# A change to a kernel

A Trainium2 kernel in Tile for eight cores. Each change is traced through the code before it is run; then its result is given, and at the end why.

## The inputs

From the reference program:

~~~python
D_MODEL = 1024
BATCH = 1
SEQ = 512
DEPTH = 2
GRID_W = 64
CTX_LEN = 256
HEAD_DIM = 64
NA_HEADS = 6
NA_WIN_R = 8
NA_WIN_C = 16
SG_GROUPS = 4
SG_CHUNK = 128
GQA_Q_HEADS = 6
GQA_KV_HEADS = 2
Q_BLOCK = 128
ROPE_THETA = 10000.0
D_A = NA_HEADS * HEAD_DIM
D_B = SG_GROUPS * HEAD_DIM
D_C = GQA_Q_HEADS * HEAD_DIM
D_MIX = D_A + D_B + D_C
D_KV_C = GQA_KV_HEADS * HEAD_DIM
IN_SIZES = (D_A, D_A, D_A, 2 * D_B, D_C, D_KV_C, D_KV_C)
D_IN = 3 * D_A + 2 * D_B + D_C + 2 * D_KV_C
D_FF = int(math.ceil(8 * D_MODEL / 3 / 256)) * 256
N_MOD = 6
ALPHA = (2 * DEPTH) ** 0.25
BETA = (8 * DEPTH) ** -0.25
LN_EPS = 1e-6
kernel_name = "hybrid_na_sgmlp_gqa_deepnorm_prefix"
_drawn_inputs = setup_float32
def setup_float32(seed: int = 0) -> dict:
    key = jax.random.key(0)
    ks = jax.random.split(key, 24)
    n = jax.random.normal
    f = jnp.float32
    return {
        "x": n(ks[0], (BATCH, SEQ, D_MODEL), f),
        "c": n(ks[1], (BATCH, D_MODEL), f),
        "ctx": n(ks[2], (BATCH, CTX_LEN, D_MODEL), f),
        "c_ctx": n(ks[3], (D_MODEL,), f),
        "w_mod": n(ks[4], (DEPTH, D_MODEL, N_MOD * D_MODEL), f) * (0.5 * D_MODEL ** -0.5),
        "b_mod": n(ks[5], (DEPTH, N_MOD * D_MODEL), f) * 0.02,
        "w_in": n(ks[6], (DEPTH, D_MODEL, D_IN), f) * D_MODEL ** -0.5,
        "rpb": n(ks[7], (DEPTH, NA_HEADS, 2 * NA_WIN_R - 1, 2 * NA_WIN_C - 1), f) * 0.02,
        "w_s": n(ks[8], (DEPTH, SG_GROUPS, SG_CHUNK, SG_CHUNK), f) * SG_CHUNK ** -0.5,
        "b_s": n(ks[9], (DEPTH, SG_GROUPS, SG_CHUNK), f) * 0.02,
        "g_sgu": 1.0 + 0.02 * n(ks[10], (DEPTH, D_B), f),
        "g_q": 1.0 + 0.02 * n(ks[11], (DEPTH, HEAD_DIM), f),
        "g_k": 1.0 + 0.02 * n(ks[12], (DEPTH, HEAD_DIM), f),
        "g_out": 1.0 + 0.02 * n(ks[13], (DEPTH, D_MIX), f),
        "w_o": n(ks[14], (DEPTH, D_MIX, D_MODEL), f) * (D_MIX ** -0.5 * BETA),
        "ln1_g": 1.0 + 0.02 * n(ks[15], (DEPTH, D_MODEL), f),
        "ln1_b": 0.02 * n(ks[16], (DEPTH, D_MODEL), f),
        "w_ffn_in": n(ks[17], (DEPTH, D_MODEL, 2 * D_FF), f) * D_MODEL ** -0.5,
        "w_ffn_out": n(ks[18], (DEPTH, D_FF, D_MODEL), f) * (D_FF ** -0.5 * BETA),
        "ln2_g": 1.0 + 0.02 * n(ks[19], (DEPTH, D_MODEL), f),
        "ln2_b": 0.02 * n(ks[20], (DEPTH, D_MODEL), f),
    }
def setup_float32(seed=0):
    import zlib
    import numpy as np
    out = dict(_drawn_inputs(seed))
    spreads = {}
    factors = {'b_mod': 3.26, 'rpb': 8.0, 'b_s': 8.0, 'g_sgu': 8.0, 'g_q': 8.0, 'g_k': 8.0, 'g_out': 8.0}
    for name, (base, spread) in spreads.items():
        noise = np.random.default_rng([zlib.crc32(name.encode()), seed]).standard_normal(out[name].shape)
        drawn = base * np.exp(spread * noise) if base else spread * noise
        out[name] = jnp.asarray(drawn.astype(out[name].dtype))
    for name, factor in factors.items():
        out[name] = (out[name] * factor).astype(out[name].dtype)
    return out
def setup_inputs():
    return {k: jnp.asarray(v).astype(jnp.bfloat16) for k, v in setup_float32(0).items()}
~~~

## The kernel

This version passes the check below. Parts that the changes do not touch are left out, as marked.

~~~python
import contextlib
import numpy as np
import concourse.bass as bass
from concourse import mybir
BF = mybir.dt.bfloat16
H = mybir.dt.float16
F32 = mybir.dt.float32
ALU = mybir.AluOpType
ACT = mybir.ActivationFunctionType
AX = mybir.AxisListType
G8 = [list(range(8))]
EPS = 1e-6
ALPHA = 4 ** 0.25
NEG = -1.0e30
NL = 2
DFF = 2816
FS = DFF // 8
# ... lines 18 to 49 left out
def kernel(tc, ins, outs):
    nc = tc.nc
    mm = nc.tensor.matmul
    tp = nc.tensor.transpose
    V, A, P, D = nc.vector, nc.scalar, nc.gpsimd, nc.sync
    out = outs[0]
    Jn, maskn, CSn = const_tables()
    J_d = nc.inline_tensor(np_bf16(Jn), name="J_d")
    mask_d = nc.inline_tensor(np_bf16(maskn), name="mask_d")
    CS_d = nc.inline_tensor(CSn, name="CS_d")
    id_d = nc.inline_tensor(np_bf16(np.eye(128)), name="id_d")
    pid = nc.sync.partition_id()
# ... lines 62 to 70 left out
    ):
        def bank2(name):
            return psS.tile([128, 2, 512], F32, tag="S", name=name)
        def bank1(name, dt=F32):
            return psB.tile([128, 512 if dt == F32 else 1024], dt, tag="B", name=name)
        stack.enter_context(tc.manual_schedule(engines={mybir.EngineType.PE, mybir.EngineType.SP}))
        A.preload_act_table_set("natural_log_exp_and_others")
        def gather(parts, stream=None):
            trig = []
            with tc.collective(replica_groups=G8, shared_outs=[p[0] for p in parts], sems=len(parts),
                               stream=stream) as cc:
                incs = []
                for (dst, src, pat), sem in zip(parts, cc.sems):
                    if pat is None:
                        incs.append(cc.remote_dma_broadcast_einops(dst, src, remote_sem=sem,
                                                                   rearrange="R P S F -> S P R F"))
                    else:
                        incs.append(cc.remote_dma_broadcast_einops(dst, src, remote_sem=sem, repeat=pat))
                    trig.append(cc.last_trigger)
                for (dst, src, pat), sem, inc in zip(parts, cc.sems, incs):
                    cc.wait_inc(sem, inc, acquire=[dst])
            return trig
        def after(dma, trig):
            tc.add_manual_dep(dma.ins, trig.ins.name, SYNC, reason="weights stream behind the exchange")
        ident = cst.tile([128, 128], BF, name="ident")
        crow = cst.tile([16, 128], BF, name="crow")
        D.dma_start(out=crow[0:8, :], in_=ins["c"][0].rearrange("(k p) -> k p", p=128))
        D.dma_start(out=crow[8:16, :], in_=ins["c_ctx"].rearrange("(k p) -> k p", p=128))
        D.dma_start(out=ident[:], in_=id_d[:, :])
        wm = {}
        def load_wm(l, j):
            t = wts.tile([128, 8, 256], BF, name=f"wm{l}{j}", tag="wm", bufs=2)
            wm[l, j] = t
            return D.dma_start(
                out=t[:],
                in_=ins["w_mod"][l, :, bass.ds(pid * 256 + j * 2048, 256)].rearrange("(k p) c -> p k c", p=128))
        xtok = act.tile([96, 1024], BF, name="xtok", tag="big", bufs=5)
# ... lines 108 to 136 stand in the diff
        identh = cst.tile([128, 128], H, name="identh")
        V.tensor_copy(identh[:], ident[:])
        ones = cst.tile([128, 128], BF, name="ones")
        V.memset(ones[:], 1.0 / 1024)
        onesf = cst.tile([128, 128], F32, name="onesf")
        V.memset(onesf[:], 1.0 / 1024)
        epsc = cst.tile([128, 1], F32, name="epsc")
        V.memset(epsc[:], EPS)
        th = wk.tile([16, 2, 128], F32, tag="fa", bufs=2, name="th")
        csil = cst.tile([16, 128], H, name="csil")
        def sigmoid(dst, src, tmp, scale=1.0):
# ... lines 148 to 164 left out
        modg = {}
        def mod_blocks(name, blocks):
# ... lines 167 to 174 left out
            snd = cst.tile([128, nb * 2, 2], F32, name=f"ms{name}")
            for bi, (l, j) in enumerate(blocks):
                c0 = l * 6 + j * 2
                V.tensor_tensor(snd[:, bi * 2:bi * 2 + 2, :], pv[:, bi * 2:bi * 2 + 2, :],
                                bcol[:, c0:c0 + 2].unsqueeze(2).to_broadcast([128, 2, 2]), op=ALU.add)
            rcv = cst.tile([128, 8, nb * 4], F32, name=f"mr{name}")
            tr = gather([(rcv[:], snd[:].rearrange("p a v -> p (a v)"), "R p f -> S p R f")])
            for bi, (l, j) in enumerate(blocks):
                m = cst.tile([128, 2, 2, 8], F32, name=f"mv{l}{j}")
# ... lines 184 to 207 stand in the diff
            with nc.allow_non_contiguous_dma(reason="small bias load"):
# ... lines 209 to 218 stand in the diff
                A.activation(sq[:, hf * 4:hf * 4 + 4, 0:n], u[:, hf * 4:hf * 4 + 4, :], ACT.Square)
            yield
            st = bank1(f"st{name}")
            sv = st[:, 0:2 * n].rearrange("p (a t) -> p a t", a=2)
            for k in range(8):
# ... lines 224 to 237 stand in the diff
            dv = d[:, :, 0:n]
            V.tensor_tensor(dv, u, mb[:, 0:n].unsqueeze(1).to_broadcast([128, 8, n]), op=ALU.subtract)
            V.tensor_tensor(dv, dv, rs[:, 0:n].unsqueeze(1).to_broadcast([128, 8, n]), op=ALU.mult)
            box.append(dv)
        def postnorm_gen(dst, xin, ypsum, gE, n, ig, l, name):
            u = wk.tile([128, 8, n], H, tag=f"u{n}", name=f"u{name}")
            for (k0, k1, yv) in ypsum:
                tmp = wk.tile([128, 8, n], H, tag=f"pn{n}", name=f"pn{name}{k0}")
                V.tensor_tensor(tmp[:, k0:k1, 0:n], yv, gE[:, k0:k1], op=ALU.mult)
# ... lines 247 to 253 left out
        def wset(l, ig, name):
            W = act.tile([128, 3, 8, 128], BF, tag="W", bufs=2, name=f"W{name}")
            t = wk.tile([128, 5, 8], F32, tag="wt", name=f"wt{name}")
            g, b = vcol[:, ig, l, :], vcol[:, ig + 1, l, :]
            c = cst.tile([128, 5], F32, name=f"wc{name}")
            ps = bank1(f"pw{name}")
            def mean(i, j):
                red = wk.tile([128, 5], F32, tag="wr", name=f"wr{name}{i}")
                V.tensor_reduce(red[:, i:j], t[:, i:j, :], axis=AX.X, op=ALU.add)
                mm(ps[:, i:j], lhsT=onesf[:], rhs=red[:, i:j], start=True, stop=True)
                V.tensor_copy(c[:, i:j], ps[:, i:j])
            V.tensor_copy(t[:, 0, :], b)
            mean(0, 1)
            V.tensor_scalar(t[:, 0, :], b, c[:, 0:1], None, op0=ALU.subtract)
            V.tensor_copy(t[:, 1, :], g)
            V.tensor_tensor(t[:, 2, :], g, g, op=ALU.mult)
            V.tensor_tensor(t[:, 3, :], g, t[:, 0, :], op=ALU.mult)
            V.tensor_tensor(t[:, 4, :], t[:, 0, :], t[:, 0, :], op=ALU.mult)
            mean(1, 5)
            V.tensor_scalar(c[:, 4:5], c[:, 4:5], EPS, None, op0=ALU.add)
# ... lines 274 to 280 stand in the diff
            u = wk.tile([128, 8, n], H, tag=f"u{n}", name=f"u{name}")
            sq = wk.tile([128, 8, n], BF, tag=f"sq{n}", name=f"sq{name}")
            for (k0, k1, yv) in ypsum:
                tmp = wk.tile([128, 8, n], H, tag=f"pn{n}", name=f"pn{name}{k0}")
                V.tensor_tensor(tmp[:, k0:k1, 0:n], yv, gE[:, k0:k1], op=ALU.mult)
                V.scalar_tensor_tensor(u[:, k0:k1, 0:n], xin[:, k0:k1, :], ALPHA, tmp[:, k0:k1, 0:n],
# ... lines 287 to 340 stand in the diff
            for g in gs:
                while step(g):
                    pass
        h = act.tile([128, 8, 96], H, tag="h", bufs=2, name="h0")
# ... lines 345 to 352 left out
        V.tensor_scalar(xh0[:], xtok[:], bag[:, 0:1], bag[:, 3:4], op0=ALU.subtract, op1=ALU.mult)
        pxh = bank1("pxh", H)
        for k in range(8):
            tp(pxh[:, k * 96:(k + 1) * 96], xh0[:, k * 128:(k + 1) * 128], identh[0:96, 0:96])
        px = bank1("px", BF)
        for k in range(8):
            tp(px[:, k * 96:(k + 1) * 96], xtok[:, k * 128:(k + 1) * 128], ident[0:96, 0:96])
        xT = act.tile([128, 8, 96], H, tag="xT", bufs=2, name="xT0")
        A.copy(xT[:].rearrange("p k t -> p (k t)"), px[:, 0:768])
# ... lines 362 to 372 stand in the diff
                    V.tensor_scalar(h[:, k, a:b], xhT[:, k, a:b], sc_, sh_, op0=ALU.mult, op1=ALU.add)
        ropeC, ropeS = [], []
        def rope_tables(l, e):
            rc = cst.tile([96, 8, 64], F32, name=f"rc{l}")
            rsn = cst.tile([96, 8, 64], F32, name=f"rsn{l}")
# ... lines 378 to 387 left out
            ropeC.append(rc)
            ropeS.append(rsn)
# ... lines 390 to 392 left out
        P.memset(bdx[:], 0.0)
        P.memset(bdc[:], 0.0)
        pc = [act.tile([128, 8, 96], H, name=f"pc{i}") for i in range(3)]
        for t in pc:
# ... lines 397 to 407 stand in the diff
            pr_ = slice(p0, p1)
            if l not in gk:
                gk[l] = act.tile([128, 8, 4, 96], H, name=f"gk{l}", tag="gk")
# ... lines 411 to 426 stand in the diff
                sh[l] = (wk.tile([96, 8, 64], H, tag="qr", name=f"qr{name}"),
                         wk.tile([96, 776], H, tag="vs", name=f"vs{name}"))
            qr, vs = sh[l]
            def rope(src, h0, h1, dsts):
                nh = h1 - h0
                qk = wk.tile([96, 384], F32, tag="rB", bufs=2, name=f"qk{name}{h0}")
                A.copy(qk[pr_, 0:nh * 64], src)
                sq = wk.tile([96, 384], F32, tag="rB", bufs=2, name=f"qsq{name}{h0}")
                A.activation(sq[pr_, 0:nh * 64], src, ACT.Square)
# ... lines 436 to 440 left out
                t1 = wk.tile([96, 384], F32, tag="rA", bufs=2, name=f"t1{name}{h0}")
                t2 = wk.tile([96, 384], F32, tag="rA", bufs=2, name=f"t2{name}{h0}")
                V.tensor_tensor(t1[pr_, 0:nh * 64], qk[pr_, 0:nh * 64],
                                ropeC[l][pr_, h0:h1, :].rearrange("p h c -> p (h c)"), op=ALU.mult)
                for s in range(2):
                    q5 = qk[pr_, 0:nh * 64].rearrange("p (h a s f) -> p (h a) s f", a=2, s=2, f=16)
                    t5 = t2[pr_, 0:nh * 64].rearrange("p (h a s f) -> p (h a) s f", a=2, s=2, f=16)
                    r5 = ropeS[l][pr_, h0:h1, :].rearrange("p h (a s f) -> p (h a) s f", a=2, s=2)
                    V.tensor_tensor(t5[:, :, s, :], q5[:, :, 1 - s, :], r5[:, :, s, :], op=ALU.mult)
                V.tensor_tensor(t1[pr_, 0:nh * 64], t1[pr_, 0:nh * 64], t2[pr_, 0:nh * 64], op=ALU.add)
                for a, b, dst in dsts:
# ... lines 452 to 457 stand in the diff
            for k in range(8):
                mm(pvv[pr_, 0:384], lhsT=hh[:, k, :], rhs=w[:, k, 768:1152], start=(k == 0), stop=(k == 7), **tpos)
            A.copy(vaug[pr_, 6:8, 0:64], pkv[pr_, 128:256].rearrange("p (h c) -> p h c", c=64))
            A.copy(vaug[pr_, 0:6, 0:64], pvv[pr_, 0:384].rearrange("p (h c) -> p h c", c=64))
            pkt = bank1(f"pkt{name}", H)
            tp(pkt[:, 0:n], qr[pr_, 6:8, :].rearrange("p a c -> p (a c)"), identh[pr_, pr_])
            V.tensor_copy(kT[:, 3, 0:n], pkt[:, 0:n])
            if n == 96:
                kp = (gk[l][:].rearrange("p r a t -> p r (a t)"), kT[:].rearrange("p a t -> p (a t)"), "R p f -> S p R f")
# ... lines 467 to 472 left out
        def project_q(l, p0, p1, name, qr, rope):
# ... lines 474 to 476 left out
            hh = h[:, :, p0:p1]
# ... lines 478 to 504 left out
        def project_z(l, p0, p1, name, vs):
# ... lines 506 to 508 left out
            hh = h[:, :, p0:p1]
# ... lines 510 to 537 left out
        def load_wo(l):
            wo[l] = wts.tile([128, 8, 1024], BF, name=f"wo{l}", tag="wo")
            return D.dma_start(out=wo[l][:], in_=ins["w_o"][l].rearrange("(k p) n -> p k n", p=128))
        def load_ffn(l):
            wfi[l] = wts.tile([128, 2, 8, FS], BF, name=f"wfi{l}", tag="wfi")
            fv = ins["w_ffn_in"][l].rearrange("(k p) n -> p k n", p=128)
            ds = [D.dma_start(out=wfi[l][:, s], in_=fv[:, :, bass.ds(pid * FS + s * DFF, FS)]) for s in range(2)]
            wfo[l] = wts.tile([128, 3, 1024], BF, name=f"wfo{l}", tag="wfo")
            ds.append(D.dma_start(out=wfo[l][:, 0:2, :],
                                  in_=ins["w_ffn_out"][l, 0:256, :].rearrange("(k p) n -> p k n", p=128)))
# ... lines 548 to 557 stand in the diff
            for d_ in wm_c:
                after(d_, trig[1])
        vcol = cst.tile([128, 5, NL, 8], F32, name="vcol")
        def cols():
            pvv_ = bank1("pvv_", BF)
            tp(pvv_[:, 0:80], vrow[:], ident[0:80, 0:80])
            V.tensor_copy(vcol[:].rearrange("p a l k -> p (a l k)"), pvv_[:, 0:80])
        biasb, wsx, wsc = [], [], []
        def bias_setup(l):
            pr_ = bank1(f"prr{l}", BF)
            tp(pr_[0:62, 0:24], rr[:, l, :], ident[0:24, 0:24])
            rT = cst.tile([62, 24], BF, name=f"rT{l}")
            V.tensor_copy(rT[:], pr_[0:62, 0:24])
            bb = cst.tile([128, 3, 8, 64], BF, name=f"bias{l}", tag="bias")
            for q in range(2):
                pbk = bank2(f"pbk{l}{q}")
                for ci in range(32):
                    cp = q * 32 + ci
                    mm(pbk[:, ci // 16, (ci % 16) * 24:(ci % 16) * 24 + 24],
                       lhsT=Jt[:, 63 - cp:127 - cp, :].rearrange("p x h -> p (x h)"), rhs=rT[:], start=True, stop=True)
                for b in range(2):
                    c0 = q * 32 + b * 16
                    V.tensor_tensor(
                        bb[:].rearrange("p a i c -> p (a i) c")[:, :, c0:c0 + 16],
                        pbk[:, b, 0:384].rearrange("p (c a) -> p a c", a=24),
                        maskt[:, c0:c0 + 16].unsqueeze(1).to_broadcast([128, 24, 16]), op=ALU.add)
            biasb.append(bb)
            wx = cst.tile([64, 2, 4, 64], BF, name=f"wsx{l}", tag="wsx")
            pwx = bank1(f"pwx{l}")
            pw = pwx[0:64, 0:512].rearrange("q (h g p) -> q h g p", h=2, g=4)
            for hf in range(2):
                for g in range(4):
                    mm(pw[:, hf, g, :], lhsT=wsr[0:64, l, g, hf * 64:hf * 64 + 64], rhs=ident[0:64, 0:64],
                       start=True, stop=True)
            V.tensor_copy(wx[:], pw)
            wsx.append(wx)
            if l == 0:
                wc = cst.tile([96, 4, 4, 32], BF, name=f"wsc{l}")
                pwc = bank1(f"pwc{l}")
                pw = pwc[64:96, 0:512].rearrange("q (h g p) -> q h g p", h=4, g=4)
                for qd in range(4):
                    for g in range(4):
                        mm(pw[:, qd, g, :], lhsT=wsr[64:96, l, g, qd * 32:qd * 32 + 32], rhs=ident[64:96, 64:96],
# ... lines 601 to 610 stand in the diff
                mm(ob, lhsT=PT[:, r, q0:q0 + qs[0]:qs[1]] if qs[1] > 1 else PT[:, r, q0:q0 + qs[0]],
                   rhs=gvt[l][:, r, vc0:vc0 + 65], start=(r == 0), stop=(r == 7), **tpos)
        def heads_of(u):
            return [(hf, 2 * u + hf if u < 3 else 6 + hf * 3 + (u - 3)) for hf in range(2)]
        def finish_heads(on, O, rows, c0, name):
            n = rows.stop - rows.start
            rden = wk.tile([96, 6], F32, tag="rden", bufs=2, name=f"rden{name}")
# ... lines 618 to 629 left out
        def attention_x(l, on, hooks):
            rows = slice(0, 64)
            Pms, PTs, Os = {}, {}, {}
            def scores(u):
                ks = u if u < 3 else 3
# ... lines 635 to 710 left out
        def spatial(l, on, rows):
            n = rows.stop - rows.start
            pmx = bank1(f"pmx{l}{rows.start}")
            if rows.start == 0:
                vx = wk.tile([64, 2, 256], H, tag="vx", name=f"vx{l}")
                V.tensor_copy(vx[:], gvt[l][0:64, bass.ds((pidv // 2) * 2, 2), 520:776])
                for g in range(4):
                    for hf in range(2):
                        mm(pmx[0:64, g * 64:g * 64 + 64], lhsT=wsx[l][:, hf, g, :], rhs=vx[:, hf, g * 64:g * 64 + 64],
                           start=(hf == 0), stop=(hf == 1))
            else:
                vcx = wk.tile([96, 4, 256], H, tag="vx", name=f"vcx{l}")
                V.tensor_copy(vcx[64:96], gvt[l][64:96, bass.ds((pidv // 4) * 4, 4), 520:776])
                for g in range(4):
                    for qd in range(4):
                        mm(pmx[64:96, g * 64:g * 64 + 64], lhsT=wsc[l][64:96, qd, g, :],
                           rhs=vcx[64:96, qd, g * 64:g * 64 + 64],
                           start=(qd == 0), stop=(qd == 3), tile_position=(64, 64))
            ms = wk.tile([96, 256], F32, tag="z", name=f"mixs{l}{rows.start}")
            V.tensor_tensor(ms[rows].rearrange("p (g c) -> p g c", c=64),
                            pmx[rows, 0:256].rearrange("p (g c) -> p g c", c=64),
                            bsr[rows, l, :].unsqueeze(2).to_broadcast([n, 4, 64]), op=ALU.add)
            V.tensor_tensor(on[rows, 384:640], ms[rows], z2s[l][rows, 0:256], op=ALU.mult)
            group_norm(on, rows, 384, 256, f"s{l}{rows.start}")
        def merge_gen(l, on, rows, xin, dst, ws, box, name):
            n = rows.stop - rows.start
            v = rows.start // 64
            poT = bank1(f"poT{name}", H) if v == 0 else psS.tile([128, 2, 1024], H, tag="S", name=f"poT{name}")[:, 0]
            oT = wk.tile([128, 8, 64], H, tag="oT", name=f"oT{name}")
            if v == 0:
                py = [bank1(f"py{name}{b}") for b in range(2)]
            else:
                pyt = bank2(f"py{name}")
                py = [pyt[:, b] for b in range(2)]
            for ka, kb in ((0, 5), (5, 8)):
                for k in range(ka, kb):
                    tp(poT[:, k * n:(k + 1) * n], on[rows, k * 128:(k + 1) * 128], identh[rows, rows])
                V.tensor_tensor(oT[:, ka:kb, 0:n], poT[:, ka * n:kb * n].rearrange("p (k t) -> p k t", t=n),
                                vcol[:, 0, l, ka:kb].unsqueeze(2).to_broadcast([128, kb - ka, n]), op=ALU.mult)
                yield
            for d in range(8):
                for k in range(8):
                    mm(py[d // 4][:, (d % 4) * n:(d % 4) * n + n], lhsT=wo[l][:, k, d * 128:(d + 1) * 128],
# ... lines 754 to 760 stand in the diff
                t = act.tile([128, 8, 8, 32], H, tag="big", bufs=5, name=f"hall{name}{i}")
                tiles.append(t)
                parts.append((t[:].rearrange("p r k t -> p r (k t)"), h2[:, i].rearrange("p k t -> p (k t)"),
                              "R p f -> S p R f"))
            box.append((tiles, gather(parts, stream="h")))
        yrs, tr_y = {}, {}
        def ffn_in(l, hall, f, gT, name):
            m = FT[f]
            ab = bank1(f"ab{name}{f}")
# ... lines 770 to 779 left out
        def ffn_out(l, gT, name):
            ys = act.tile([128, 8, 8, 32], H, tag="big", bufs=5, name=f"ys{name}")
            for d2 in range(4):
# ... lines 783 to 789 left out
                src = py[:].rearrange("p (d s t) -> p s d t", d=2, s=8)
# ... lines 791 to 796 left out
        def ffn_stream(l, items):
# ... lines 798 to 808 left out
            yield from ffn_out(l, *prev)
        def post_gen(l, i, dst, x1, name, hdst=None):
            sl = slice(i * 32, i * 32 + 32)
            ps = bank1(f"ysum{name}")
            for r in range(8):
                mm(ps[:, 0:256], lhsT=identh[:], rhs=yrs[name][:, r, :], start=(r == 0), stop=(r == 7))
            yv = [(0, 8, ps[:, 0:256].rearrange("p (k t) -> p k t", k=8))]
# ... lines 816 to 841 stand in the diff
        def hall_c():
            drain(C)
            return hc[0][0][0]
        xN = act.tile([128, 8, 96], H, tag="xT", bufs=2, name="xT1")
        h1 = act.tile([128, 8, 96], H, tag="h", bufs=2, name="h1")
        F = ffn_stream(0, [("a0", lambda: hx[0][0][0]), ("b0", lambda: hx[0][0][1]), ("c0", hall_c)])
# ... lines 848 to 852 left out
        after(load_wm(1, 2), hx[0][1][1])
        go(F, C, F, C, F, C)
        go(F, C, F)
        mod_blocks("d", [(1, 2)])
# ... lines 857 to 863 stand in the diff
        for d_ in load_win(1, [(0, 384), (1664, 2048), (1152, 1664)]) + [load_wo(1)]:
            after(d_, tr_y["b0"][0])
        go(F)
        drain(Pa)
        Pb = post_gen(0, 1, xN, x1, "b0", h1)
        go(Pb, F, Pb, F)
        drain(F)
        for d_ in load_ffn(1):
            after(d_, tr_y["c0"][0])
        drain(Pb)
        bias_setup(1)
        h = h1
        Pc = post_gen(0, 2, xN, x1, "c0", h1)
        go(Pc)
        pjx = project_kv(1, 0, 64, "x1")
        drain(Pc)
        project_kv(1, 64, 96, "c1")
        project_q(1, 0, 64, "x1", pjx[0], pjx[1])
        on2 = act.tile([96, 1024], H, name="on2", tag="ons")
# ... lines 883 to 889 stand in the diff
        def final(i, nm):
            sl = slice(i * 32, i * 32 + 32)
            yield from post_gen(1, i, xF, x2, nm)
            yield
            pf = bank1(f"pfin{i}", H)
            for k in range(8):
                tp(pf[0:32, k * 128:(k + 1) * 128], xF[:, k, sl], identh[:])
            fin = act.tile([32, 1024], BF, name=f"fin{i}", tag="big", bufs=5)
# ... lines 898 to 904 left out
        drain(F, Pa, final(1, "b1"))
~~~

## The check

Each version is built for the chip and then run in the instruction-level simulator with its race detector on. The run must end, and the outputs must be finite and agree with the reference within bounds. A version can fail by a data race, a semaphore race, a deadlock, NaN or inf, wrong values, a read of memory that it has not written, or a refusal by the build. The simulator fills memory that was never written with NaN and refuses most reads of bytes that still belong to an earlier tile. Tile gives a tile its slot at its first write; tiles of one tag take their slots in the order in which the code first writes them, while other ready work may be reordered; a deadlock over slots is found when the kernel is built.

## Change 1, to the kernel above

~~~diff
--- before.py
+++ after.py
@@ -108,29 +108,40 @@
         D.dma_start(out=xtok[0:64, :], in_=ins["x"][0])
         D.dma_start(out=xtok[64:96, :], in_=ins["ctx"][0])
         brow = [cst.tile([2, 128], BF, name="brow0"), cst.tile([10, 128], BF, name="brow1")]
-        def load_brow(lj):
-            dst = brow[0][:] if lj == 0 else brow[1][2 * lj - 2:2 * lj, :]
-            return D.dma_start(out=dst, in_=ins["b_mod"][lj // 3, bass.ds(pid * 256 + (lj % 3) * 2048, 256)].rearrange(
-                "(t p) -> t p", p=128))
-        load_brow(0)
+        def load_brow(l):
+            ds = []
+            for j in range(3):
+                lj = l * 3 + j
+                dst = brow[0][:] if lj == 0 else brow[1][2 * lj - 2:2 * lj, :]
+                if lj:
+                    ds.append(D.dma_start(out=dst, in_=ins["b_mod"][l, bass.ds(pid * 256 + j * 2048, 256)].rearrange(
+                        "(t p) -> t p", p=128)))
+            return ds
+        D.dma_start(out=brow[0][:], in_=ins["b_mod"][0, bass.ds(pid * 256, 256)].rearrange("(t p) -> t p", p=128))
         load_wm(0, 0)
+        Jt = cst.tile([62, 128, 2], BF, name="Jt")
+        D.dma_start(out=Jt[:], in_=J_d[:, :, :])
+        maskt = cst.tile([128, 64], BF, name="maskt")
+        D.dma_start(out=maskt[:], in_=mask_d[:, :])
+        rr = cst.tile([24, NL, 62], BF, name="rr")
+        def load_rr(l):
+            return [D.dma_start(out=rr[pr * 8:(pr + 1) * 8, l, :].rearrange("i (h d) -> i h d", h=2),
+                                in_=ins["rpb"][l, 2 * pr:2 * pr + 2, bass.ds(7 - pid, 8), :].rearrange("h i d -> i h d"))
+                    for pr in range(3)]
+        load_rr(0)
         win = {}
         def load_win(l, pieces):
             if l not in win:
                 win[l] = wts.tile([128, 8, 2304], BF, name=f"win{l}", tag="win")
             wv = ins["w_in"][l].rearrange("(k p) n -> p k n", p=128)
             return [D.dma_start(out=win[l][:, :, a:b], in_=wv[:, :, a:b]) for a, b in pieces]
-        load_win(0, [(384, 768)])
+        load_win(0, [(2048, 2304)])
         CSt = cst.tile([96, 2, 64], F32, name="CSt")
         D.dma_start(out=CSt[:], in_=CS_d[bass.ds(pid, 1), :, :, :].rearrange("a p s f -> (a p) s f"))
         gqk = cst.tile([96, 2, NL, 64], BF, name="gqk")
         gsg = cst.tile([96, NL, 256], BF, name="gsg")
         for i, nm in enumerate(("g_q", "g_k")):
             D.dma_start(out=gqk[:, i], in_=ins[nm][:, :].unsqueeze(0).broadcast_to([96, NL, 64]))
-        D.dma_start(out=gsg[:], in_=ins["g_sgu"][:, :].unsqueeze(0).broadcast_to([96, NL, 256]))
-        Jt = cst.tile([62, 128, 2], BF, name="Jt")
-        maskt = cst.tile([128, 64], BF, name="maskt")
-        rr = cst.tile([24, NL, 62], BF, name="rr")
         wsr = cst.tile([96, NL, 4, 128], BF, name="wsr")
         bsr = cst.tile([96, NL, 4], BF, name="bsr")
         vrow = cst.tile([80, 128], BF, name="vrow")
@@ -184,24 +195,22 @@
                 src = rcv[:, :, bi * 4:(bi + 1) * 4].rearrange("p r (t v) -> p r t v", v=2)
                 for half in range(2):
                     for v in range(2):
-                        V.tensor_copy(m[:, half, v, :].rearrange("p (r t) -> p r t", t=2), src[:, half * 4:half * 4 + 4, :, v])
+                        plus1 = 1.0 if (j, half) in ((0, 1), (2, 0)) else 0.0
+                        V.tensor_scalar(m[:, half, v, :].rearrange("p (r t) -> p r t", t=2),
+                                        src[:, half * 4:half * 4 + 4, :, v], plus1, None, op0=ALU.add)
                 modg[l, j] = m
             return tr
+        def mraw(l, which, v):
+            return modg[l, which // 2][:, which % 2, v, :]
         def mcol(l, which, v, n):
             return modg[l, which // 2][:, which % 2, v, :].unsqueeze(2).to_broadcast([128, 8, n])
         tr_a = mod_blocks("a", [(0, 0)])
-        for d_ in load_win(0, [(2048, 2304), (768, 1152), (0, 384)]):
+        for d_ in load_win(0, [(384, 768), (768, 1152), (0, 384), (1664, 2048)]):
             after(d_, tr_a[0])
-        D.dma_start(out=Jt[:], in_=J_d[:, :, :])
-        D.dma_start(out=maskt[:], in_=mask_d[:, :])
         p2 = (pid % 2) * 64
         p4 = (pid % 4) * 32
         def load_small(l):
             ds = []
-            for pr in range(3):
-                ds.append(D.dma_start(
-                    out=rr[pr * 8:(pr + 1) * 8, l, :].rearrange("i (h d) -> i h d", h=2),
-                    in_=ins["rpb"][l, 2 * pr:2 * pr + 2, bass.ds(7 - pid, 8), :].rearrange("h i d -> i h d")))
             ds.append(D.dma_start(out=wsr[0:64, l], in_=ins["w_s"][l, :, bass.ds(p2, 64), :].rearrange("g p q -> p g q")))
             ds.append(D.dma_start(out=wsr[64:96, l],
                                   in_=ins["w_s"][l, :, bass.ds(p4, 32), :].rearrange("g p q -> p g q")))
@@ -209,10 +218,9 @@
                 ds.append(D.dma_start(out=bsr[0:64, l], in_=ins["b_s"][l, :, bass.ds(p2, 64)].rearrange("g p -> p g")))
                 ds.append(D.dma_start(out=bsr[64:96, l], in_=ins["b_s"][l, :, bass.ds(p4, 32)].rearrange("g p -> p g")))
             return ds
-        load_small(0)
-        load_win(0, [(1664, 2048)])
-        for i, nm in enumerate(("g_out", "ln1_g", "ln1_b", "ln2_g", "ln2_b")):
-            D.dma_start(out=vrow[i * 16:(i + 1) * 16, :], in_=ins[nm].rearrange("l (k p) -> (l k) p", p=128))
+        def load_vrow():
+            return [D.dma_start(out=vrow[i * 16:(i + 1) * 16, :], in_=ins[nm].rearrange("l (k p) -> (l k) p", p=128))
+                    for i, nm in enumerate(("g_out", "ln1_g", "ln1_b", "ln2_g", "ln2_b"))]
         def ln_gen(u, n, name, box):
             sq = wk.tile([128, 8, n], BF, tag=f"sq{n}", name=f"sq{name}")
             for hf in range(2):
@@ -224,14 +232,14 @@
                 mm(sv[:, 0, :], lhsT=ones[:], rhs=u[:, k, :], start=(k == 0), stop=(k == 7))
             for k in range(8):
                 mm(sv[:, 1, :], lhsT=ones[:], rhs=sq[:, k, 0:n], start=(k == 0), stop=(k == 7))
-            m2 = wk.tile([128, 64], F32, tag="m2", bufs=2, name=f"m2{name}")
+            m2 = wk.tile([128, 32], F32, tag="m2", name=f"m2{name}")
             A.activation(m2[:, 0:n], sv[:, 0, :], ACT.Square)
-            mb = wk.tile([128, 64], H, tag="mb", bufs=2, name=f"mb{name}")
+            mb = wk.tile([128, 32], H, tag="mb", name=f"mb{name}")
             V.tensor_copy(mb[:, 0:n], sv[:, 0, :])
-            va = wk.tile([128, 64], F32, tag="va", bufs=2, name=f"va{name}")
+            va = wk.tile([128, 32], F32, tag="va", name=f"va{name}")
             V.tensor_tensor(va[:, 0:n], sv[:, 1, :], m2[:, 0:n], op=ALU.subtract)
             V.tensor_scalar(va[:, 0:n], va[:, 0:n], 0.0, None, op0=ALU.max)
-            rs = wk.tile([128, 64], H, tag="rs", bufs=2, name=f"rs{name}")
+            rs = wk.tile([128, 32], H, tag="rs", name=f"rs{name}")
             A.activation(va[:, 0:n], va[:, 0:n], ACT.Ln, bias=epsc[:])
             A.activation(rs[:, 0:n], va[:, 0:n], ACT.Exp, scale=-0.5)
             d = wk.tile([128, 8, n], H, tag=f"lnd{n}", name=f"d{name}")
@@ -274,7 +282,7 @@
             V.tensor_scalar(c[:, 1:2], c[:, 1:2], -1.0, None, op0=ALU.mult)
             V.tensor_scalar(c[:, 3:4], c[:, 3:4], -1.0, None, op0=ALU.mult)
             for i in range(3):
-                A.activation(W[:, i], t[:, 1 + i, :].unsqueeze(2).to_broadcast([128, 8, 128]), ACT.Copy, scale=1.0 / 1024)
+                P.tensor_scalar(W[:, i], t[:, 1 + i, :].unsqueeze(2).to_broadcast([128, 8, 128]), 1.0 / 1024, None, op0=ALU.mult)
             return W, c
         def twonorm_gen(xdst, xin, ypsum, gE, n, ig, l, ws, scE, shE, hdsts, name, bank=None):
             W, c = ws
@@ -287,54 +295,73 @@
                                        op0=ALU.mult, op1=ALU.add)
                 A.activation(sq[:, k0:k1, 0:n], u[:, k0:k1, 0:n], ACT.Square)
             yield
-            st = (bank or bank1)(f"st{name}")
-            st = st[:, 0] if bank else st
-            sv = st[:, 0:6 * n].rearrange("p (a t) -> p a t", a=6)
-            for a, wt, src in ((0, None, u), (1, None, sq), (2, 0, u), (3, 1, u), (4, 2, u), (5, 1, sq)):
+            if bank:
+                st2 = bank(f"st{name}")
+                stA, stB = st2[:, 0], st2[:, 1]
+            else:
+                stA, stB = bank1(f"stA{name}"), bank1(f"stB{name}")
+            sa = stA[:, 0:2 * n].rearrange("p (a t) -> p a t", a=2)
+            sb = stB[:, 0:4 * n].rearrange("p (a t) -> p a t", a=4)
+            for o, wt, src in ((sa[:, 0], None, u), (sa[:, 1], None, sq), (sb[:, 0], 0, u), (sb[:, 1], 1, u),
+                               (sb[:, 2], 2, u), (sb[:, 3], 1, sq)):
                 for k in range(8):
-                    mm(sv[:, a, :], lhsT=ones[:] if wt is None else W[:, wt, k, :], rhs=src[:, k, 0:n],
+                    mm(o, lhsT=ones[:] if wt is None else W[:, wt, k, :], rhs=src[:, k, 0:n],
                        start=(k == 0), stop=(k == 7))
             sc = wk.tile([128, 8, n], F32, tag=f"sc{n}", name=f"sc{name}")
-            m, va, rs, a1, b1, c1, t1, t2 = [sc[:, i, 0:n] for i in range(8)]
+            m, va, rs, a1, b1, c1, t1, t2 = [sc[:, i] for i in range(8)]
+            sB = wk.tile([128, 4, n], F32, tag=f"sB{n}", name=f"sB{name}")
             hb = wk.tile([128, 4, n], H, tag=f"hb{n}", name=f"hb{name}")
-            mh, rh, m2h, r2h = [hb[:, i, 0:n] for i in range(4)]
-            def bc(v_):
-                return v_.unsqueeze(1).to_broadcast([128, 8, n])
-            V.tensor_copy(m, sv[:, 0, :])
+            mh, rh, m2h, r2h = [hb[:, i] for i in range(4)]
+            def bc(v_, ks=8):
+                return v_.unsqueeze(1).to_broadcast([128, ks, n])
+            V.tensor_copy(m, sa[:, 0])
             V.tensor_tensor(t1, m, m, op=ALU.mult)
-            V.tensor_tensor(va, sv[:, 1, :], t1, op=ALU.subtract)
+            V.tensor_tensor(va, sa[:, 1], t1, op=ALU.subtract)
             V.tensor_scalar(va, va, 0.0, None, op0=ALU.max)
-            A.activation(rs, va, ACT.Ln, bias=epsc[:])
-            A.activation(rs, rs, ACT.Exp, scale=-0.5)
+            A.activation(t2, va, ACT.Ln, bias=epsc[:])
+            A.activation(rh, t2, ACT.Exp, scale=-0.5)
+            A.activation(rs, t2, ACT.Exp, scale=-0.5)
             V.tensor_copy(mh, m)
             d = wk.tile([128, 8, n], H, tag=f"lnd{n}", name=f"d{name}")
-            dv = d[:, :, 0:n]
-            V.tensor_tensor(dv, u[:, :, 0:n], bc(mh), op=ALU.subtract)
-            V.scalar_tensor_tensor(a1, m, c[:, 1:2], sv[:, 2, :], op0=ALU.mult, op1=ALU.add)
-            V.scalar_tensor_tensor(c1, m, c[:, 3:4], sv[:, 4, :], op0=ALU.mult, op1=ALU.add)
-            V.tensor_scalar(b1, m, c[:, 2:3], None, op0=ALU.mult)
-            V.scalar_tensor_tensor(b1, sv[:, 3, :], -2.0, b1, op0=ALU.mult, op1=ALU.add)
-            V.tensor_tensor(b1, b1, m, op=ALU.mult)
-            V.tensor_tensor(b1, b1, sv[:, 5, :], op=ALU.add)
-            V.tensor_tensor(t1, a1, a1, op=ALU.mult)
-            V.tensor_tensor(b1, b1, t1, op=ALU.subtract)
-            V.tensor_tensor(b1, b1, rs, op=ALU.mult)
-            V.scalar_tensor_tensor(b1, c1, 2.0, b1, op0=ALU.mult, op1=ALU.add)
-            V.tensor_tensor(b1, b1, rs, op=ALU.mult)
-            V.tensor_scalar(b1, b1, c[:, 4:5], EPS, op0=ALU.add, op1=ALU.max)
+            dv = d[:]
+            V.tensor_tensor(dv, u[:], bc(mh), op=ALU.subtract)
+            V.tensor_copy(sB[:], sb)
+            P.tensor_scalar(a1, m, c[:, 1:2], None, op0=ALU.mult)
+            P.tensor_tensor(a1, a1, sB[:, 0], op=ALU.add)
+            P.tensor_scalar(b1, m, c[:, 2:3], None, op0=ALU.mult)
+            P.tensor_tensor(b1, b1, sB[:, 1], op=ALU.subtract)
+            P.tensor_tensor(b1, b1, sB[:, 1], op=ALU.subtract)
+            P.tensor_tensor(b1, b1, m, op=ALU.mult)
+            P.tensor_tensor(b1, b1, sB[:, 3], op=ALU.add)
+            P.tensor_tensor(t1, a1, a1, op=ALU.mult)
+            P.tensor_tensor(b1, b1, t1, op=ALU.subtract)
+            P.tensor_scalar(c1, m, c[:, 3:4], 2.0, op0=ALU.mult, op1=ALU.mult)
+            P.tensor_tensor(c1, c1, sB[:, 2], op=ALU.add)
+            P.tensor_tensor(c1, c1, sB[:, 2], op=ALU.add)
+            P.tensor_tensor(b1, b1, rs, op=ALU.mult)
+            P.tensor_tensor(b1, b1, c1, op=ALU.add)
+            P.tensor_tensor(b1, b1, rs, op=ALU.mult)
+            P.tensor_scalar(b1, b1, c[:, 4:5], EPS, op0=ALU.add, op1=ALU.max)
+            P.tensor_tensor(a1, a1, rs, op=ALU.mult)
+            P.tensor_scalar(m2h, a1, c[:, 0:1], None, op0=ALU.add)
             A.activation(t2, b1, ACT.Ln)
             A.activation(r2h, t2, ACT.Exp, scale=-0.5)
-            V.tensor_copy(rh, rs)
             V.tensor_tensor(dv, dv, bc(rh), op=ALU.mult)
-            V.tensor_tensor(a1, a1, rs, op=ALU.mult)
-            V.tensor_scalar(m2h, a1, c[:, 0:1], None, op0=ALU.add)
-            V.tensor_tensor(dv, dv, vcol[:, ig, l, :].unsqueeze(2).to_broadcast([128, 8, n]), op=ALU.mult)
-            V.tensor_tensor(xdst, dv, vcol[:, ig + 1, l, :].unsqueeze(2).to_broadcast([128, 8, n]), op=ALU.add)
-            V.tensor_tensor(dv, xdst, bc(m2h), op=ALU.subtract)
-            V.tensor_tensor(dv, dv, bc(r2h), op=ALU.mult)
-            V.scalar_tensor_tensor(dv, scE, 1.0, dv, op0=ALU.add, op1=ALU.mult)
-            for i, hd_ in hdsts:
-                V.tensor_tensor(hd_, dv[:, :, i * 32:(i + 1) * 32], shE, op=ALU.add)
+            ks = 5
+            def affine(dsts, src, scol, bcol_):
+                for k in range(ks, 8):
+                    for o, sl_ in dsts:
+                        A.activation(o[:, k], src[:, k, sl_], ACT.Identity, scale=scol[:, k:k + 1], bias=bcol_[:, k:k + 1])
+                V.tensor_tensor(src[:, 0:ks], src[:, 0:ks], scol[:, 0:ks].unsqueeze(2).to_broadcast([128, ks, n]), op=ALU.mult)
+                for o, sl_ in dsts:
+                    w_ = sl_.stop - sl_.start
+                    V.tensor_tensor(o[:, 0:ks], src[:, 0:ks, sl_], bcol_[:, 0:ks].unsqueeze(2).to_broadcast([128, ks, w_]),
+                                    op=ALU.add)
+            affine([(xdst, slice(0, n))], dv, vcol[:, ig, l, :], vcol[:, ig + 1, l, :])
+            e = wk.tile([128, 8, n], H, tag=f"pn{n}", name=f"e{name}")
+            V.tensor_tensor(e[:], xdst, bc(m2h), op=ALU.subtract)
+            V.tensor_tensor(e[:], e[:], bc(r2h), op=ALU.mult)
+            affine([(hd_, slice(i * 32, i * 32 + 32)) for i, hd_ in hdsts], e[:], scE, shE)
         def step(g):
             return next(g, StopIteration) is not StopIteration
         def drain(*gs):
@@ -362,11 +389,9 @@
         xhT = wk.tile([128, 8, 96], H, tag="rB", bufs=2, name="xhT0")
         V.tensor_copy(xhT[:].rearrange("p k t -> p (k t)"), pxh[:, 0:768])
         m0 = modg[0, 0]
-        sc1 = cst.tile([128, 2, 8], F32, name="sc1")
-        V.tensor_scalar(sc1[:], m0[:, 1], 1.0, None, op0=ALU.add)
         for k in range(8):
             for v, (a, b) in enumerate(((0, 64), (64, 96))):
-                sc_, sh_ = sc1[:, v, k:k + 1], m0[:, 0, v, k:k + 1]
+                sc_, sh_ = m0[:, 1, v, k:k + 1], m0[:, 0, v, k:k + 1]
                 if v and k < 6:
                     A.activation(h[:, k, a:b], xhT[:, k, a:b], ACT.Identity, bias=sh_, scale=sc_)
                 else:
@@ -397,11 +422,11 @@
             P.memset(t[:], 0.0)
         rope_tables(1, P)
         gk, gvt, z2s, sh = {}, {}, {}, {}
-        wz = cst.tile([128, 512], BF, name="wz")
+        wz = cst.tile([128, 256], BF, name="wz")
         P.memset(wz[:], 0.0)
         def warm(bank, n):
-            for _ in range(n):
-                mm(bank[:, 0:512], lhsT=ident[:], rhs=wz[:], start=True, stop=True)
+            for _ in range(2 * n):
+                mm(bank[:, 0:256], lhsT=ident[:], rhs=wz[:], start=True, stop=True)
         def project_kv(l, p0, p1, name, gate=None):
             w = win[l]
             n = p1 - p0
@@ -411,16 +436,8 @@
                 gvt[l] = act.tile([96, 8, 776], H, name=f"gv{l}", tag="gv")
             hh = h[:, :, p0:p1]
             tpos = dict(tile_position=(0, 64)) if p0 else {}
-            kT = wk.tile([128, 4, 96], H, tag=f"kT{p0}", name=f"kT{name}")
-            pkz = bank1(f"pk{name}")
-            if n == 96:
-                warm(pkz, 9)
-            for pr in range(3):
-                for k in range(8):
-                    mm(pkz[:, pr * n:(pr + 1) * n], lhsT=w[:, k, 384 + pr * 128:384 + (pr + 1) * 128],
-                       rhs=hh[:, k, :], start=(k == 0), stop=(k == 7))
-            A.copy(kT[:, 0:3, 0:n], pkz[:, 0:3 * n].rearrange("p (a t) -> p a t", a=3))
             pkv = bank1(f"pkv{name}")
+            warm(pkv, 6 if n == 96 else 0)
             for k in range(8):
                 mm(pkv[pr_, 0:256], lhsT=hh[:, k, :], rhs=w[:, k, 2048:2304], start=(k == 0), stop=(k == 7), **tpos)
             if p0 == 0:
@@ -452,6 +469,13 @@
                     V.tensor_tensor(dst, t1[pr_, a * 64:b * 64].rearrange("p (h c) -> p h c", c=64),
                                     ss[pr_, a:b].unsqueeze(2).to_broadcast([n, b - a, 64]), op=ALU.mult)
             rope(pkv[pr_, 0:128], 6, 8, [(0, 2, qr[pr_, 6:8, :])])
+            kT = wk.tile([128, 4, 96], H, tag=f"kT{p0}", name=f"kT{name}")
+            pkz = bank1(f"pk{name}")
+            for pr in range(3):
+                for k in range(8):
+                    mm(pkz[:, pr * n:(pr + 1) * n], lhsT=w[:, k, 384 + pr * 128:384 + (pr + 1) * 128],
+                       rhs=hh[:, k, :], start=(k == 0), stop=(k == 7))
+            A.copy(kT[:, 0:3, 0:n], pkz[:, 0:3 * n].rearrange("p (a t) -> p a t", a=3))
             vaug = vs[:, 0:520].rearrange("p (h c) -> p h c", c=65)
             V.memset(vaug[pr_, :, 64:65], 1.0)
             pvv = bank1(f"pvv{name}")
@@ -548,10 +572,9 @@
             ds.append(D.dma_start(out=wfo[l][0:96, 2, :], in_=ins["w_ffn_out"][l, 256:352, :]))
             return ds
         def gate0(trig):
-            ds = load_win(0, [(1152, 1664)])
-            for lj in range(1, 6):
-                load_brow(lj)
-            ds += [load_wm(0, 1), load_wm(0, 2), load_wo(0)] + load_ffn(0) + load_small(1)
+            ds = [D.dma_start(out=gsg[:], in_=ins["g_sgu"][:, :].unsqueeze(0).broadcast_to([96, NL, 256]))]
+            ds += load_win(0, [(1152, 1664)]) + load_vrow() + load_small(0) + load_brow(0)
+            ds += [load_wm(0, 1), load_wm(0, 2), load_wo(0)] + load_ffn(0) + load_brow(1) + load_small(1) + load_rr(1)
             for d_ in ds:
                 after(d_, trig[1])
             wm_c = [load_wm(1, j) for j in range(2)]
@@ -601,10 +624,9 @@
                            start=True, stop=True, tile_position=(64, 64))
                 V.tensor_copy(wc[64:96], pw)
                 wsc.append(wc)
+        bias_setup(0)
         pj0 = project_kv(0, 0, 96, "j0", gate0)
         project_q(0, 0, 96, "j0", pj0[0], pj0[1])
-        bias_setup(0)
-        cols()
         def pv_(ob, PT, q0, qs, hd, u, l, tpos):
             vc0 = hd * 65 if u < 3 else 390 + (hd - 6) // 3 * 65
             for r in range(8):
@@ -754,7 +776,7 @@
                        rhs=oT[:, k, 0:n], start=(k == 0), stop=(k == 7))
             yv = [(b * 4, b * 4 + 4, py[b][:, 0:4 * n].rearrange("p (k t) -> p k t", k=4)) for b in range(2)]
             h2 = act.tile([128, 2, 8, 32], H, tag="h2", bufs=2, name=f"h2{name}")
-            yield from twonorm_gen(dst, xin, yv, mcol(l, 2, v, n), n, 1, l, ws, mcol(l, 4, v, n), mcol(l, 3, v, 32),
+            yield from twonorm_gen(dst, xin, yv, mcol(l, 2, v, n), n, 1, l, ws, mraw(l, 4, v), mraw(l, 3, v),
                                    [(i, h2[:, i]) for i in range(n // 32)], name, bank2 if v else None)
             parts, tiles = [], []
             for i in range(n // 32):
@@ -816,26 +838,29 @@
             if hdst is None:
                 yield from postnorm_gen(dst[:, :, sl], x1[:, :, sl], yv, mcol(l, 5, i // 2, 32), 32, 3, l, f"q{name}")
             else:
-                yield from twonorm_gen(dst[:, :, sl], x1[:, :, sl], yv, mcol(l, 5, i // 2, 32), 32, 3, l, ws2,
-                                       mcol(l + 1, 1, i // 2, 32), mcol(l + 1, 0, i // 2, 32), [(0, hdst[:, :, sl])],
+                yield from twonorm_gen(dst[:, :, sl], x1[:, :, sl], yv, mcol(l, 5, i // 2, 32), 32, 3, l, ws[2],
+                                       mraw(l + 1, 1, i // 2), mraw(l + 1, 0, i // 2), [(0, hdst[:, :, sl])],
                                        f"q{name}")
         XR, CR = slice(0, 64), slice(64, 96)
         ons = act.tile([96, 1024], H, name="ons", tag="ons")
         def mods_b():
             bias_cols(1)
             mod_blocks("b", [(0, 1), (0, 2)])
-        attention_x(0, ons, {1: lambda: project_z(0, 0, 96, "j0", pj0[2]), 2: mods_b, 6: lambda: spatial(0, ons, XR)})
+        ws = {}
+        def wsets():
+            cols()
+            ws[1] = wset(0, 1, "a")
+            ws[2] = wset(0, 3, "b")
+        attention_x(0, ons, {2: lambda: project_z(0, 0, 96, "j0", pj0[2]), 3: mods_b, 4: wsets, 6: lambda: spatial(0, ons, XR)})
         x1 = act.tile([128, 8, 96], H, tag="x1", name="x10")
         hx, hc = [], []
         def chain_x():
-            yield from merge_gen(0, ons, XR, xT[:, :, XR], x1[:, :, XR], ws1, hx, "x0")
+            yield from merge_gen(0, ons, XR, xT[:, :, XR], x1[:, :, XR], ws[1], hx, "x0")
         def chain_c():
             yield from attention_c(0, ons)
             spatial(0, ons, CR)
             yield
-            yield from merge_gen(0, ons, CR, xT[:, :, CR], x1[:, :, CR], ws1, hc, "c0")
-        ws1 = wset(0, 1, "a")
-        ws2 = wset(0, 3, "b")
+            yield from merge_gen(0, ons, CR, xT[:, :, CR], x1[:, :, CR], ws[1], hc, "c0")
         X, C = chain_x(), chain_c()
         while step(X):
             step(C)
@@ -857,7 +882,7 @@
         drain(C)
         for d_ in load_win(1, [(384, 768), (2048, 2304), (768, 1152)]):
             after(d_, hc[0][1][0])
-        ws3 = wset(1, 1, "c")
+        ws[3] = wset(1, 1, "c")
         go(F)
         Pa = post_gen(0, 0, xN, x1, "a0", h1)
         go(Pa, F, F, Pa, F)
@@ -883,7 +908,7 @@
         attention_x(1, on2, {0: lambda: project_z(1, 0, 64, "x1", pjx[2]), 6: lambda: spatial(1, on2, XR)})
         x2 = act.tile([128, 8, 96], H, tag="x1", name="x11")
         hx = []
-        drain(merge_gen(1, on2, XR, xN[:, :, XR], x2[:, :, XR], ws3, hx, "x1o"))
+        drain(merge_gen(1, on2, XR, xN[:, :, XR], x2[:, :, XR], ws[3], hx, "x1o"))
         F = ffn_stream(1, [("a1", lambda: hx[0][0][0]), ("b1", lambda: hx[0][0][1])])
         allw = wts.tile([128, 8, 2304], BF, name="allw", tag="win")
         xF = act.tile([128, 8, 64], H, tag="xT", bufs=2, name="xF")
~~~

### Trace

1. The hunks, in order.
- 108: `load_brow` becomes per layer; `Jt`, `maskt` and `load_rr(0)` move early; the first `win0` piece is (2048, 2304); the `gsg` load leaves this place.
- 184: `mod_blocks` folds +1 into two `m` halves; `mraw` is new; the gated `win0` pieces change; the `rr` loads leave `load_small`.
- 209: the calls `load_small(0)`, `load_win(0, [(1664, 2048)])` and the `vrow` loop go; `load_vrow` is defined.
- 224: the tags m2, mb, va, rs shrink to 32 columns and lose `bufs=2`.
- 274: the W scaling moves from ScalarE to GpSimd.
- 287: `twonorm_gen` uses two PSUM banks, `sB`, GpSimd arithmetic and `affine`.
- 362: `sc1` goes.
- 397: `wz` is [128, 256] and `warm` runs 2n matmuls.
- 411 and 452: the `pkz` matmuls move after the rope.
- 548: `gate0` loads `gsg`, `vrow`, `load_small(0)`, `load_brow(0)`, `load_brow(1)` and `load_rr(1)`.
- 601: `bias_setup(0)` moves ahead of `project_kv`; `cols()` leaves.
- 754, 816, 857, 883: `mraw` arguments, the `ws` dict, and `wsets` at hook 4.

2. `brow` coverage. `load_brow(0)` runs lj = 0, 1, 2 and skips 0: rows 0:2 and 2:4 of `brow[1]`. `load_brow(1)` has lj = 3, 4, 5: rows 4:6, 6:8, 8:10. All ten rows are written, and `brow[0]` is loaded directly. `bias_cols(1)`, whose body is left out, is called in `mods_b`, traced after `gate0`. This closes for the printed call.

3. `win0` coverage. Early (2048, 2304); then (384, 768), (768, 1152), (0, 384), (1664, 2048); `gate0` adds (1152, 1664). The union is 0 to 2304 with no gap. `project_kv` reads 384:1152 and 2048:2304, all loaded before it is traced.

4. The +1 fold. `(j, half)` (0, 1) is which = 1 and (2, 0) is which = 4. Those are the scales: `m0[:, 1]` in the h loop, `mraw(l, 4, v)` in merge, and `mraw(l + 1, 1, ...)` in post. The shifts are which = 0 and 3, the gates 2 and 5, each with 0.0 added. The old `op0=ALU.add` with 1.0 in `scalar_tensor_tensor` is gone, as is `sc1`, so nothing is added twice.

5. `twonorm_gen` algebra. New a1 = m*c1 + s2. New b1 = (m*c2 - 2*s3)*m + s5 - a1², with s3 = `sB[:, 1]` subtracted twice. `c1` is m*c3*2 + 2*s4, added after one multiplication by rs; the second rs and c4 follow. This equals the old sequence. `sB` keeps the order W0 u, W1 u, W2 u, W1 sq, matching old sv slots 2 to 5. `a1` is squared before it is scaled by rs. The values agree.

6. Are the new GpSimd operands legal? The Trainium skill's PSUM page says GpSimd cannot touch PSUM. Every `P.` line reads `m`, `a1`, `b1`, `c1`, `rs`, `c` or `sB`, all from wk or cst tiles; the PSUM values pass through `V.tensor_copy(sB[:], sb)` and `V.tensor_copy(m, sa[:, 0])`. In `wset` the source `t` is a wk tile. No PSUM operand reaches GpSimd.

7. `affine` ranges. ScalarE handles k = 5, 6, 7, reading `src[:, k]`; VectorE multiplies `src[:, 0:5]` in place. The two parts are disjoint. For n = 64, `hdsts` gives slices 0:32 and 32:64; for n = 32, one slice. Shapes agree. `e` takes tag pn{n}, the shape of the finished `tmp`; that tile's last read precedes `e`.

8. Shrunk tags. `ln_gen` slices `m2[:, 0:n]` with 32 columns. Its printed caller is `postnorm_gen` with n = 32. That fits. `warm` writes 256 columns of a 512-column bank and reads `wz[:]`, 256 wide; `pkv` is restarted afterwards by `start=(k == 0)`.

9. `vcol` and `gsg`. `cols()` now runs inside `wsets` at hook 4 of `attention_x(0, ...)`, before `wset`, which reads `vcol`. `merge_gen` reads it later still. `load_vrow()` is in `gate0`, traced earlier. `gsg` is also loaded there, ahead of hook 2's `project_z`. Closed for printed readers.

10. What does the moved `bias_setup(0)` read? Its first part reads `rr[:, 0, :]`, `Jt` and `maskt`. `load_rr(0)` runs pr = 0, 1, 2 and fills rows 0:8, 8:16, 16:24 of layer 0; the other two are loaded whole. Those three have writers ahead of it, which is evidently why they were moved.

11. The second part reads `lhsT=wsr[0:64, l, g, hf * 64:hf * 64 + 64]`, first trip l = 0, hf = 0, g = 0: partitions 0:64, columns 0:64. Who writes these bytes? The only printed writers are in `load_small`: `out=wsr[0:64, l]` and `out=wsr[64:96, l]`. The old call `load_small(0)` after its definition is deleted. The replacement is in `gate0`: `ds += load_win(0, [(1152, 1664)]) + load_vrow() + load_small(0) + load_brow(0)`.

12. When is `gate0` called? It is passed as `gate` in `pj0 = project_kv(0, 0, 96, "j0", gate0)`. The new order is `bias_setup(0)` and then that line. The call of `gate` inside `project_kv` is left out, but it cannot precede the entry to `project_kv`. So all eight wsx matmuls (hf 0..1, g 0..3) are traced before any DMA into `wsr` exists. The `l == 0` branch then reads `wsr[64:96, 0, g, ...]` for sixteen more, equally unwritten.

13. Could dependency tracking repair this? Dependencies follow traced accesses: the later DMA is a write after these reads, so it would be ordered behind them, and PE is manually scheduled in code order. Could an omitted line fill `wsr`? Its declaration and the old `load_small(0)` site stand whole in the diff, and `bias_setup` is printed from its head through the `wsc` copy with no memset. No printed line gives `wsr` any data first. In the old order `load_small(0)` preceded everything, so the read was sound; the move took `rr` along but not `wsr`.

14. Remaining places. `bias_setup(1)` follows `load_small(1)` and `load_rr(1)` in `gate0`, so it is sound. `bsr` is read in `spatial`, after `gate0`. `ws[1]` and `ws[2]` are set at hook 4, before `chain_x` is stepped; `ws[3]` reuses the W slot of `ws[1]`, whose last readers are in the drained chains X and C.

15. Weighing. The arithmetic, engine and coverage changes close. One fault is certain on every schedule: the wsx matmuls of `bias_setup(0)` read `wsr` before its first write. A tile also receives its slot only at its first write, so the read has no valid bytes behind it; a NaN result, or a slot deadlock from the write waiting on the read, is not to be expected. The forecast is a read of memory never written.

Verdict before the run: it reads memory that it has not written, or goes out of bounds (chance of passing: 3 in 100).

### Result

The version read memory that it had not written, or went out of bounds.

~~~text
concourse.bass_interp.WorkerFailure: Worker process crashed during simulation: 1 (exit code 1), 2 (exit code 1), 3 (exit code 1), 4 (exit code 1), 6 (exit code 1), 8 (exit code 1)
Worker 1 raised RuntimeError: Attempt to read data for sbuf tensor wsr_148 (id: 19) accessed memory that's uninitialized
(The other workers' errors are in this exception's `raised`, and on stderr.)
~~~

## Trying a fix

Steps 10 to 13 found this fault: the uninitialized `wsr_148` that Worker 1 reports is the `wsr` tile which `bias_setup(0)` reads before `gate0` issues `load_small(0)`. The repair issues that load once, ahead of `bias_setup(0)`, and leaves the moved setup in place.

~~~diff
--- before.py
+++ after.py
@@ -219,4 +219,5 @@
                 ds.append(D.dma_start(out=bsr[64:96, l], in_=ins["b_s"][l, :, bass.ds(p4, 32)].rearrange("g p -> p g")))
             return ds
+        load_small(0)
         def load_vrow():
             return [D.dma_start(out=vrow[i * 16:(i + 1) * 16, :], in_=ins[nm].rearrange("l (k p) -> (l k) p", p=128))
@@ -574,5 +575,5 @@
         def gate0(trig):
             ds = [D.dma_start(out=gsg[:], in_=ins["g_sgu"][:, :].unsqueeze(0).broadcast_to([96, NL, 256]))]
-            ds += load_win(0, [(1152, 1664)]) + load_vrow() + load_small(0) + load_brow(0)
+            ds += load_win(0, [(1152, 1664)]) + load_vrow() + load_brow(0)
             ds += [load_wm(0, 1), load_wm(0, 2), load_wo(0)] + load_ffn(0) + load_brow(1) + load_small(1) + load_rr(1)
             for d_ in ds:
~~~

`load_small(0)` returns to its former place and fills rows 0:64 and 64:96 of layer 0 before both groups of reads; `load_small(1)` still precedes `bias_setup(1)`. No tile or byte of space is added, and the load waits on nothing that `bias_setup(0)` produces. What remains is a second fault in the untested parts. A pass is likely but not certain. Chance of passing: 85 in 100.

The patched version passed the check.

The run confirms that the early `load_small(0)` cures the fault: `wsr` layer 0 is loaded before `bias_setup(0)` reads it, and the feared second fault did not show in the simulator; the patched version was not run on a chip. It gives up one part of the change: the layer-0 loads of `wsr` and `bsr` no longer wait for `trig[1]`. The other hunks passed only together.

## Why change 1 failed

The deciding rule, that a matmul's read of a tile needs an earlier write to that tile, is shown by the message for `wsr`. The dependency of a load traced after the reads can only order it behind them. In the passing kernel the early `load_small(0)` protected the same lines. A chip, not run, would be harmed too: by the code's order the weights are built from whatever SBUF held before.

The trace in hindsight. The forecast was right. Steps 11 and 12 decided it. The message settles step 13's doubt whether an omitted line fills `wsr`. Two steps are inexact without touching the verdict: step 6's list of GpSimd inputs leaves out `t1`, a slice of the same wk tile, and step 8 names `postnorm_gen` as the printed caller of `ln_gen`, though no call of `ln_gen` is printed.

Step 15's "a slot deadlock from the write waiting on the read" did not occur; the simulator met the unwritten bytes. Steps 2, 8 and 9 rest partly on left-out lines (`bias_cols`, the rest of `postnorm_gen`, `project_z`); the patched version keeps those parts, so its pass supports them.

To carry over. When a setup function is moved earlier and its loads are regrouped behind a gate, list every tile that the whole function reads and find the load of each before the new call. Here `rr` moved along and `wsr` did not.
